# A change to a kernel

A Trainium2 kernel in raw Bass. Each change is traced through the code before it is run; then its result is given, and at the end why.

## The inputs

From the reference program:

~~~python
D_MODEL = 1024
BATCH = 1
SEQ = 512
DEPTH = 2
N_MIXERS = 2
N_ATTN_LAYERS = (DEPTH + 1) // 2
N_RWKV_LAYERS = DEPTH // 2
HEAD_DIM = 64
N_HEADS = D_MODEL // HEAD_DIM
N_META = 16
BLOCK = 128
D_FF = ((-(-8 * D_MODEL // 3)) + 255) // 256 * 256
DECAY_LORA = max(32, int(round(1.8 * D_MODEL ** 0.5 / 32)) * 32)
AAA_LORA = max(32, int(round(1.8 * D_MODEL ** 0.5 / 32)) * 32)
MV_LORA = max(32, int(round(1.3 * D_MODEL ** 0.5 / 32)) * 32)
GATE_LORA = max(32, int(round(0.6 * D_MODEL ** 0.8 / 32)) * 32)
RMS_EPS = 1e-6
GN_EPS = 64e-5
L2_EPS = 1e-12
kernel_name = 'hybrid_stickbreak_rwkv7_block'
_drawn_inputs = setup_inputs
def setup_inputs(seed: int = 0) -> dict:
    key = jax.random.key(seed)
    ks = jax.random.split(key, 32)
    D, H, N, F = D_MODEL, N_HEADS, HEAD_DIM, D_FF
    NA, NR = N_ATTN_LAYERS, N_RWKV_LAYERS
    def nrm(k, shape, scale):
        return jax.random.normal(k, shape, jnp.float32) * scale
    return {
        'x': nrm(ks[0], (BATCH, SEQ, D), 1.0),
        'meta_tokens': nrm(ks[1], (N_META, D), 1.0),
        'attn_norm': 1.0 + nrm(ks[2], (NA, D), 0.05),
        'w_qkv': nrm(ks[3], (NA, D, 3 * D), D ** -0.5),
        'w_o_attn': nrm(ks[4], (NA, D, D), D ** -0.5),
        'rwkv_norm': 1.0 + nrm(ks[5], (NR, D), 0.05),
        'rwkv_mu': jax.random.uniform(ks[6], (NR, 6, D), jnp.float32),
        'w_rkv': nrm(ks[7], (NR, 3, D, D), D ** -0.5),
        'w_o_rwkv': nrm(ks[8], (NR, D, D), D ** -0.5),
        'w0': jax.random.uniform(ks[9], (NR, D), jnp.float32, minval=-6.5, maxval=-1.5),
        'w1': nrm(ks[10], (NR, D, DECAY_LORA), D ** -0.5),
        'w2': nrm(ks[11], (NR, DECAY_LORA, D), DECAY_LORA ** -0.5),
        'a0': nrm(ks[12], (NR, D), 0.1),
        'a1': nrm(ks[13], (NR, D, AAA_LORA), D ** -0.5),
        'a2': nrm(ks[14], (NR, AAA_LORA, D), AAA_LORA ** -0.5),
        'v0': 1.0 + nrm(ks[15], (NR, D), 0.1),
        'v1': nrm(ks[16], (NR, D, MV_LORA), D ** -0.5),
        'v2': nrm(ks[17], (NR, MV_LORA, D), MV_LORA ** -0.5),
        'g1': nrm(ks[18], (NR, D, GATE_LORA), D ** -0.5),
        'g2': nrm(ks[19], (NR, GATE_LORA, D), GATE_LORA ** -0.5),
        'k_k': 0.85 + nrm(ks[20], (NR, D), 0.05),
        'k_a': 1.0 + nrm(ks[21], (NR, D), 0.05),
        'r_k': nrm(ks[22], (NR, H, N), 0.1),
        'ln_x_w': 1.0 + nrm(ks[23], (NR, D), 0.05),
        'ln_x_b': nrm(ks[24], (NR, D), 0.01),
        'ffn_norm': 1.0 + nrm(ks[25], (DEPTH, D), 0.05),
        'w_ffn_in': nrm(ks[26], (DEPTH, D, 2 * F), D ** -0.5),
        'w_ffn_out': nrm(ks[27], (DEPTH, F, D), F ** -0.5),
        'final_norm': 1.0 + nrm(ks[28], (D,), 0.05),
    }
def setup_inputs(seed=0):
    import zlib
    import numpy as np
    out = dict(_drawn_inputs(seed))
    spreads = {}
    factors = {'w1': 2.951,
     'w2': 2.902,
     'a0': 3.776,
     'v0': 72.452,
     'k_k': 2.712,
     'ln_x_w': 2.853,
     'ln_x_b': 8.0,
     'v1': 2.739,
     'v2': 2.753}
    for name, (base, spread) in spreads.items():
        noise = np.random.default_rng([zlib.crc32(name.encode()), seed]).standard_normal(out[name].shape)
        drawn = base * np.exp(spread * noise) if base else spread * noise
        out[name] = jnp.asarray(drawn.astype(out[name].dtype))
    for name, factor in factors.items():
        out[name] = (out[name] * factor).astype(out[name].dtype)
    return out
~~~

## The kernel

This version passes the check below. Parts that the changes do not touch are left out, as marked.

~~~python
import math
import concourse.bass as bass
from concourse import mybir
from concourse.alu_op_type import AluOpType as ALU
from contextlib import ExitStack
F32 = mybir.dt.float32
F32R = mybir.dt.float32r
ACT = mybir.ActivationFunctionType
ds = bass.ds
P = 128
D = 1024
T = 528
META = 16
SEQ = T - META
KT = D // P
# ... lines 16 to 26 left out
CHUNKS = -(-T // C)
TP = CHUNKS * C
PAD = TP - T
# ... lines 30 to 84 left out
def vcol(k, name, which=0):
# ... lines 86 to 88 left out
    rows, _, cols = src.shape
# ... lines 90 to 92 left out
def split_lo(k, j, kt):
    k.nc.vector.tensor_tensor(k.w_lo[j][:, 0:kt, :], k.raw[j][:, 0:kt, :],
                              k.w_hi[j][:, 0:kt, :].bitcast(F32), ALU.subtract).then_inc(k.lo_ready[j].h, 1)
# ... lines 96 to 99 left out
def gemm_sync(k, sp, g, nxt):
# ... lines 101 to 107 left out
    if nxt is not None:
# ... lines 109 to 129 left out
class Attention:
# ... lines 131 to 152 left out
        b.rows = area.tile("rows", [P, 2, P])
# ... lines 154 to 176 left out
    def wait_freed(self, eng, i):
        eng.wait_ge(self.k.psum_free[i % 2].h, i // 2 + 2)
# ... lines 179 to 198 left out
        for n, (name, which) in enumerate(VECTORS):
# ... lines 200 to 279 left out
    def vector(self, dve):
# ... lines 281 to 285 left out
        def low(m):
            dve.wait_ge(self.xh_r.h, m + 1)
            nc.vector.scalar_tensor_tensor(k.x_lo[:, m, :], k.res[:, m, :], gain(m), k.x_hi[:, m, :].bitcast(F32), ALU.mult,
                                           ALU.subtract).then_inc(self.xl_r.h, 1)
# ... lines 290 to 318 left out
        def rest_low(p, hp):
            n = 4 * p + 2 * hp + 1
            dve.wait_ge(self.rhi_r.h, n + 1)
            nc.vector.tensor_tensor(self.part(b.rest_lo[hp], 1), self.part(b.rest[hp], 1),
                                    self.part(b.rest_hi[hp], 1).bitcast(F32), ALU.subtract).then_inc(self.rlo_far.h, 1)
        def later_keys(p, hp):
# ... lines 325 to 327 left out
            for step, (to, width, skip) in enumerate(((2, 16, 128), (1, 144, 128), (0, 272, 128))):
# ... lines 329 to 331 left out
                nc.vector.tensor_tensor(own, own, b.rest[hp][:, at[to + 1]:at[to + 1] + width], ALU.add)\
                    .then_inc(self.add_r.h, 1)
        def sums_low(p, hp):
            dve.wait_ge(self.shi_r.h, 2 * p + hp + 1)
            nc.vector.tensor_tensor(b.sum_lo[hp][:], b.rest[hp][:, 512:SCORES], b.sum_hi[hp][:].bitcast(F32),
                                    ALU.subtract).then_inc(self.slo_r.h, 1)
# ... lines 338 to 358 left out
        for p in range(PAIRS):
# ... lines 360 to 389 left out
            nc.vector.tensor_tensor(b.o_lo[:, p, 0:META], k.psg[:, 1, 0:META], b.o_hi[:, p, 0:META].bitcast(F32), ALU.subtract)
            nc.vector.tensor_tensor(b.o_lo[:, p, META:T], k.psg[:, 0, :], b.o_hi[:, p, META:T].bitcast(F32),
                                    ALU.subtract).then_inc(self.olo_r.h, 1)
            if not last:
                evict(3 * p + 4, 1)
    def gpsimd(self, pool):
# ... lines 396 to 424 left out
        nc.gpsimd.tensor_tensor(b.acc[:], b.sq[0][:], b.sq[1][:], ALU.add).then_inc(self.acc_r.h, 2)
        for m in range(2, KT - 1):
            pool.wait_ge(self.sq_r.h, m + 1)
            pool.wait_ge(self.acc_r.h, m)
            nc.gpsimd.tensor_tensor(b.acc[:], b.acc[:], b.sq[m % 2][:], ALU.add).then_inc(self.acc_r.h, 1)
        for p in range(PAIRS):
            for hp in range(2):
                n = 4 * p + 2 * hp
                pool.wait_ge(self.rhi_r.h, n + 1)
                nc.gpsimd.tensor_tensor(self.part(b.rest_lo[hp], 0), self.part(b.rest[hp], 0),
                                        self.part(b.rest_hi[hp], 0).bitcast(F32), ALU.subtract).then_inc(self.rlo_near.h, 1)
# ... lines 436 to 616 left out
        out.append(Gemm(columns(w_in, (0, KT), lambda i, j, half=half: j * FT + half * FHALF + i), KT, FHALF,
                        fresh=fresh and half == 0))
# ... lines 619 to 633 left out
def unit_products(k, pe, u, rows, spans, x_hi, x_lo, first, last):
    j = u % 2
    for c, (at, size) in enumerate(spans):
# ... lines 637 to 644 left out
class Mlp:
    def __init__(self, k, n, wo, stages, nxt, first):
        self.k, self.n, self.nxt, self.tail, self.first = k, n, nxt, n == 1, first
        self.u0 = 2 * k.bodies
        self.spans = [(0, HALF), (HALF, HALF)] if n == 0 else [(META, SEQ)]
        self.t0 = self.spans[0][0]
        self.size = self.spans[0][1]
# ... lines 652 to 658 left out
        if nxt is not None:
# ... lines 660 to 669 left out
    def psum(self, j):
        return self.k.psg[:, 2 * j:2 * j + len(self.spans), 0:self.size]
# ... lines 672 to 679 left out
    def out_part(self, pe, i, t):
        for c in range(len(self.spans)):
# ... lines 682 to 684 left out
    def wait_done(self, eng, i):
        u = self.u0 + i
        eng.wait_ge(self.k.unit_done[u % 2].h, u // 2 + 1)
    def wait_freed(self, eng, i):
        u = self.u0 + i
        eng.wait_ge(self.k.psum_free[u % 2].h, u // 2 + 2)
# ... lines 691 to 710 left out
    def scalar(self, act, b):
# ... lines 712 to 721 left out
        nc.scalar.activation(self.cols(k.rstd), k.psx[:, 0:len(self.spans), 0:self.size], ACT.Ln, scale=1.0 / D,
# ... lines 723 to 743 left out
    def vector(self, dve, b):
        k, nc = self.k, self.k.nc
        def accumulate(m):
            dve.wait_ge(self.sq_r.h, m + 1)
            if m == 1:
                nc.vector.tensor_tensor(b.acc[:, self.t0:T], b.sq[0][:, self.t0:T], b.sq[1][:, self.t0:T],
                                        ALU.add).then_inc(self.acc_r.h, 2)
            elif m > 1:
                dve.wait_ge(self.acc_r.h, m)
                nc.vector.tensor_tensor(b.acc[:, self.t0:T], b.acc[:, self.t0:T], b.sq[m % 2][:, self.t0:T],
                                        ALU.add).then_inc(self.acc_r.h, 1)
        def accumulate_tail(m, c=0):
            cols = slice(self.t0, T) if self.tail else slice(c * HALF, c * HALF + HALF)
            dve.wait_ge(self.sq_r.h, KT * (1 + c) + m + 1)
            if m == 1:
                nc.vector.tensor_tensor(b.acc[:, cols], b.sq[0][:, cols], b.sq[1][:, cols], ALU.add).then_inc(self.acc_r.h, 2)
            elif m > 1:
                dve.wait_ge(self.acc_r.h, KT + (KT - 1) * c + m)
                nc.vector.tensor_tensor(b.acc[:, cols], b.acc[:, cols], b.sq[m % 2][:, cols], ALU.add).then_inc(self.acc_r.h, 1)
        def low(m):
            dve.wait_ge(self.xh_r.h, m + 1)
            nc.vector.scalar_tensor_tensor(b.x_lo[:, m, self.t0:T], k.res[:, m, self.t0:T], self.gain(m),
                                           b.x_hi[:, m, self.t0:T].bitcast(F32), ALU.mult,
                                           ALU.subtract).then_inc(self.xl_r.h, 1)
        def residual(i, m):
            self.wait_done(dve, i)
            if self.n == 0 and i == 0:
                row = k.res[:, m, :]
                nc.vector.tensor_tensor(row[:, 0:HALF], row[:, 0:HALF], self.bank(i, 0), ALU.add)
                nc.vector.tensor_tensor(row[:, HALF:T], row[:, HALF:T], self.bank(i, 1), ALU.add).then_inc(self.freed(i), 1)
                return
            if self.n == 0 and i == 1:
                row = self.cols(k.res[:, m, :])
                nc.vector.tensor_tensor(row, row, k.psx[:, 0:2, 0:HALF], ALU.add).then_inc(self.freed(i), 1)
                return
            row = self.cols(k.res[:, m, :])
            nc.vector.tensor_tensor(row, row, self.psum(i % 2), ALU.add).then_inc(self.freed(i), 1)
        def residual_half(i, m, c):
            self.wait_done(dve, i)
            row = k.res[:, m, c * HALF:c * HALF + HALF]
            nc.vector.tensor_tensor(row, row, self.bank(i, c), ALU.add).then_inc(self.freed(i), 1)
        def last_halves():
            first = self.nxt
            first.small_low(dve)
            beside = {1: 'N0 N1 M0 N2', 2: 'M1 L0 N3 M2', 3: 'L1 N4 M3 L2', 4: 'N5 M4 L3 N6', 5: 'M5 L4 N7 M6', 6: 'L5 M7 L6 L7'}
            for c in range(2):
                for m in range(KT):
# ... lines 791 to 794 left out
                    ops = beside.get(m, '').split() if c else []
# ... lines 796 to 816 left out
        for half in range(2):
            for r in range(FHALF):
# ... lines 819 to 839 left out
                if r == FHALF - 1:
                    dve.wait_ge(self.mh_r.h, c + 1)
                    nc.vector.tensor_tensor(b.mid_lo[:, r, self.t0:T], b.up[:, self.t0:T],
                                            b.mid_hi[:, r, self.t0:T].bitcast(F32), ALU.subtract).then_inc(self.ml_r.h, 1)
# ... lines 844 to 885 left out
    def next_norm(self, act, b):
        k, nc, first = self.k, self.k.nc, self.nxt
# ... lines 888 to 896 left out
        beside = {1: 'P0 P1 H0', 2: 'P2 H1 P3', 3: 'H2 P4 H3', 4: 'P5 H4 P6', 5: 'H5 P7', 6: 'H6 H7'}
        for c in range(2):
            for m in range(KT):
# ... lines 900 to 909 left out
                if c == 1:
                    for op in beside.get(m, '').split():
# ... lines 912 to 962 left out
    def gpsimd(self, pool, b):
# ... lines 964 to 969 left out
        for half in range(2):
            for r in range(FHALF - 1):
                c = half * FHALF + r
                pool.wait_ge(self.mh_r.h, c + 1)
                nc.gpsimd.tensor_tensor(b.mid_lo[:, r, self.t0:T], b.up[:, self.t0:T],
                                        b.mid_hi[:, r, self.t0:T].bitcast(F32), ALU.subtract).then_inc(self.ml_r.h, 1)
    def tensor(self, pe, b):
# ... lines 977 to 982 left out
        def products(i, rows, x_hi, x_lo, count, spans=None):
            return unit_products(k, pe, self.u0 + i, rows, spans or self.spans, x_hi, x_lo, 0, count - 1)
# ... lines 985 to 990 left out
        for half in range(2):
            for i in range(self.gate_unit(half, 0), self.out_unit(half, 0)):
                u = begin(i)
                if i == KT:
# ... lines 995 to 997 left out
                    for c in range(1, len(self.spans)):
# ... lines 999 to 1001 left out
                    for c in range(len(self.spans)):
# ... lines 1003 to 1005 left out
                    for c, (at, size) in enumerate(self.spans):
# ... lines 1007 to 1012 left out
            for m in range(2 * KT if halved else KT):
                i = self.out_unit(half, m)
                u = begin(i)
                spans = [m // KT] if halved else range(len(self.spans))
                if m == 0:
                    for c in spans:
# ... lines 1019 to 1023 left out
                    for c in spans:
                        done = self.part(pe, i, FHALF - 1, b.mid_hi, b.mid_lo, FHALF, c)
                else:
                    for c in spans:
# ... lines 1028 to 1037 left out
    def part(self, pe, i, t, x_hi, x_lo, count, c):
        k, (at, size) = self.k, self.spans[c]
# ... lines 1040 to 1046 left out
        k, first = self.k, self.first
# ... lines 1048 to 1082 left out
def mlp_first(k, att, wo, stages, nxt, r):
# ... lines 1084 to 1086 left out
    arr = 4 * KT * TP
    mids, rows = Area(k.nc, r.base + 4 * arr, r.put_base), Area(k.nc, r.base + 2 * arr, r.base + 3 * arr)
# ... lines 1089 to 1092 left out
def mlp_last(k, wo, stages, out, r):
# ... lines 1094 to 1096 left out
    row, arr, mid = 4 * T, 4 * KT * TP, 4 * FHALF * T
# ... lines 1098 to 1125 left out
    for n, (first, second, rank) in LORA.items():
# ... lines 1127 to 1131 left out
    for n, which in (('r', 0), ('k', 1), ('v_big', 2)):
# ... lines 1133 to 1135 left out
def real(t, m):
    return t[:, ds(m, 1), PAD:TP].rearrange("p o (a b) -> p (o a) b", a=2)
def row(t, m, cols=slice(None)):
    return t[:, ds(m, 1), cols].rearrange("p o t -> p (o t)")
def repeated(t, width):
    rows, parts, _ = t.shape
    return t[:, :, 0:width].rearrange("p t (o l) -> p t o l", o=1).broadcast_to([rows, parts, P // width, width])
# ... lines 1143 to 1156 left out
V2, W2, G1, A1, A2 = 2, 11, 14, 20, 22
V_UNITS = (0, 1, 3, 4, 5, 6, 7, 8)
# ... lines 1159 to 1161 left out
MIX_V, MIX_W, MIX_K, MIX_G, MIX_A, MIX_R = (KT * n for n in range(6))
class Front:
    def __init__(self, k, d, r, mus, lora, u0):
        self.k, self.d, self.r, self.u0 = k, d, r, u0
        mixed = [('v', 2), ('w', 3), ('k', 1), ('g', 5), ('a', 4), ('r', 0)]
        self.mu = [mus[n] for n, _ in mixed]
        self.omu = [which for _, which in mixed]
# ... lines 1169 to 1172 left out
        for second, name in ((V2, 'v'), (W2, 'w'), (A2, 'a')):
# ... lines 1174 to 1177 left out
        for units, name in ((V_UNITS, 'v_big'), (K_UNITS, 'k'), (R_UNITS, 'r')):
            for m, i in enumerate(units):
                self.srcs[i] = lora[name].src(m // 2, m % 2)
        (self.const_r, self.rs_r, self.pads_r, self.xn_r, self.part_r, self.mix_r, self.hi_r, self.even_r, self.odd_r,
         self.spilled, self.vf_in, self.hid_h, self.hid_l, self.turn_d, self.turn_r, self.v_step,
         self.sq_r, self.sums_d, self.spread_d, self.clip_r, self.root_r, self.norm_r, self.ka_r, self.kk_r, self.gh_hi,
         self.small_in, self.small_r, self.small_d) = (
            k.sem("f_" + n) for n in (
                "const", "rstd", "pads", "h", "part", "mixed", "x_hi", "lo_even", "lo_odd", "spilled", "v_first_in",
                "hid_hi", "hid_lo", "second", "second_read", "v_step", "k_sq", "k_sums", "spread", "clip", "root",
# ... lines 1188 to 1194 left out
    def small_low(self, dve):
        self.small_lo(dve, 0)
# ... lines 1197 to 1200 left out
    def small_lo(self, dve, n):
        r, width = self.r, self.widths[n]
        dve.wait_ge(self.small_r.h, 2 * n + 1)
        self.k.nc.vector.tensor_tensor(by_width(r.small_lo[n][:], width), repeated(r.small_raw[n], width),
                                       by_width(r.small_hi[n][:].bitcast(F32), width), ALU.subtract).then_inc(self.small_r.h, 1)
# ... lines 1206 to 1209 left out
    def dest(self, n):
# ... lines 1211 to 1214 left out
        return r.b_hi[:, m, :], low[:, m, PAD:TP]
    def wait_done(self, eng, i):
        u = self.u0 + i
        eng.wait_ge(self.k.unit_done[u % 2].h, u // 2 + 1)
    def wait_freed(self, eng, i):
        u = self.u0 + i
        eng.wait_ge(self.k.psum_free[u % 2].h, u // 2 + 2)
# ... lines 1222 to 1225 left out
    def spans(self, n):
        return [(META, SEQ)] if n >= MIX_R else [(0, HALF), (HALF, HALF)]
    def wait_low(self, eng, n):
        eng.wait_ge((self.odd_r if n % 2 else self.even_r).h, KT // 2 + n // 2 + 1)
    def wait_low_half(self, eng, m, c):
        eng.wait_ge((self.odd_r if m % 2 else self.even_r).h, c * KT // 2 + m // 2 + 1)
# ... lines 1232 to 1245 left out
    def mix_half(self, dve, m, c):
# ... lines 1247 to 1250 left out
        self.k.nc.vector.scalar_tensor_tensor(tmp, self.r.xn[:, m, self.cols(c)], self.mu[0](m), tmp, ALU.mult,
                                              ALU.add).then_inc(self.mix_r.h, 1)
# ... lines 1253 to 1256 left out
    def low_half(self, dve, m, c):
        hi, lo = self.dest(m)
        dve.wait_ge(self.hi_r.h, KT * c + m + 1)
        self.k.nc.vector.tensor_tensor(lo[:, self.cols(c)], self.r.tmp[m][:, self.cols(c)], hi[:, self.cols(c)].bitcast(F32),
                                       ALU.subtract).then_inc((self.odd_r if m % 2 else self.even_r).h, 1)
    def weights_hi(self, act, i):
        if i in (V2, W2, A2):
            act.wait_ge(self.small_in.h, 16 * {V2: 5, W2: 6, A2: 7}[i])
        if i in self.narrow:
            k, j, u, width = self.k, (self.u0 + i) % 2, self.u0 + i, self.narrow[i]
            act.wait_ge(k.raw_loaded[j].h, 16 * (u // 2 + 1))
            act.wait_ge(k.unit_done[j].h, u // 2)
            k.nc.scalar.activation(by_width(k.w_hi[j][:, 0:KT, :], width), repeated(k.raw[j][:, 0:KT, :], width), ACT.Copy)\
                .then_inc(k.hi_ready[j].h, 1)
            return
        unit_hi(self.k, act, self.u0 + i, KT)
    def weights_lo(self, dve, i):
        k, j = self.k, (self.u0 + i) % 2
        if i == V2:
            dve.wait_ge(k.hi_ready[j].h, (self.u0 + i) // 2 + 1)
            k.nc.vector.tensor_tensor(k.w_hi[j][C:P, 0:KT, :], k.raw[j][C:P, 0:KT, :],
                                      k.w_hi[j][C:P, 0:KT, :].bitcast(F32), ALU.subtract).then_inc(k.lo_ready[j].h, 1)
            return
        if i in self.narrow:
            width = self.narrow[i]
            dve.wait_ge(k.hi_ready[j].h, (self.u0 + i) // 2 + 1)
            k.nc.vector.tensor_tensor(by_width(k.w_lo[j][:, 0:KT, :], width), repeated(k.raw[j][:, 0:KT, :], width),
                                      by_width(k.w_hi[j][:, 0:KT, :].bitcast(F32), width), ALU.subtract)\
                .then_inc(k.lo_ready[j].h, 1)
            return
        unit_lo(k, dve, self.u0 + i, KT)
    def part(self, act, n):
        m = n % KT
        self.wait_low(act, n - AHEAD)
        self.k.nc.scalar.activation(self.r.tmp[n % AHEAD][:], self.r.xn[:, m, 1:T + 1], ACT.Copy,
                                    scale=self.r.omu[:, self.omu[n // KT], m:m + 1]).then_inc(self.part_r.h, 1)
    def mix(self, dve, n):
        m, tmp = n % KT, self.r.tmp[n % AHEAD]
        dve.wait_ge(self.part_r.h, KT + n + 1)
        self.k.nc.vector.scalar_tensor_tensor(tmp[:], self.r.xn[:, m, 0:T], self.mu[n // KT](m), tmp[:], ALU.mult,
                                              ALU.add).then_inc(self.mix_r.h, 1)
    def high(self, act, n):
        if n == MIX_W:
            act.wait_ge(self.spilled.h, 16)
        if n == MIX_G:
            act.wait_ge(self.small_d.h, 2)
        if n in (MIX_K, MIX_A, MIX_R):
            self.wait_done(act, {MIX_K: V_UNITS[-1], MIX_A: G1 + 1, MIX_R: K_UNITS[-1]}[n])
        act.wait_ge(self.mix_r.h, KT + n + 1)
        self.k.nc.scalar.activation(self.dest(n)[0], self.r.tmp[n % AHEAD][:], ACT.Copy).then_inc(self.hi_r.h, 1)
    def low(self, eng, n):
        hi, lo = self.dest(n)
        eng.wait_ge(self.hi_r.h, KT + n + 1)
        eng.tensor_tensor(lo, self.r.tmp[n % AHEAD][:], hi.bitcast(F32), ALU.subtract)\
            .then_inc((self.odd_r if n % 2 else self.even_r).h, 1)
    def sync(self, sp):
        k, r = self.k, self.r
        for i in range(2, FRONT_UNITS):
            unit_load(k, sp, self.u0 + i, self.srcs[i], KT)
            if i in (V2, W2, A2):
                rank = self.srcs[i].shape[0]
                for at in range(rank, P, rank):
                    sp.dma_start(k.raw[(self.u0 + i) % 2][at:at + rank, 0:KT, :], self.srcs[i]).then_inc(self.small_in.h, 16)
            if i == 3:
                sp.wait_ge(self.rs_r.h, 2)
                sp.dma_start(r.kk_in[:, :, PAD:TP], k.v_first).then_inc(self.vf_in.h, 16)
                sp.dma_start(k.res_kept, k.res[:]).then_inc(self.spilled.h, 16)
    def scalar(self, act):
        k, r, nc = self.k, self.r, self.k.nc
        def second(which, out, bias):
            for m in range(KT):
                if m < KT - 1:
                    act.wait_ge(self.turn_d.h, (KT - 1) * which + m + 1)
                else:
                    self.wait_done(act, (V2, W2, A2)[which])
                nc.scalar.activation(real(out, m), k.psx[:, 2 * (m % 2):2 * (m % 2) + 2, 0:HALF], ACT.Sigmoid,
                                     bias=bias(m)).then_inc(self.turn_r.h, 1)
        def evict(out, units, m):
            self.wait_done(act, units[m])
            nc.scalar.activation(real(out, m), halves(k, (self.u0 + units[m]) % 2), ACT.Copy)\
# ... lines 1337 to 1345 left out
        def v_copy(m):
            self.wait_done(act, V_UNITS[m])
            nc.scalar.activation(real(r.vv, m), halves(k, (self.u0 + V_UNITS[m]) % 2), ACT.Copy)\
                .then_inc(self.freed(V_UNITS[m]), 1)
        def r_evict(m):
            i = R_UNITS[m]
            self.wait_done(act, i)
            nc.scalar.activation(r.rr[:, m, C:TP], k.psg[:, 2 * ((self.u0 + i) % 2), :], ACT.Copy)\
# ... lines 1354 to 1358 left out
        def k_evict(m):
            act.wait_ge(self.v_step.h, 3 * m + 3)
            evict(r.kk_in, K_UNITS, m)
        def square(m):
            if m >= 2:
                act.wait_ge(self.sums_d.h, m - 1)
            self.wait_freed(act, K_UNITS[m] if m else W2)
            nc.scalar.activation(r.sq[m % 2][:].rearrange("p (a b) -> p a b", a=2), real(r.kk_in, m), ACT.Square,
                                 scale=vcol(k, 'k_k')(m)).then_inc(self.sq_r.h, 1)
        def key_scale(m):
            if m >= 2:
                act.wait_ge(self.kk_r.h, 2 * (m - 1))
            act.wait_ge(self.turn_r.h, 2 * KT + m + 1)
            nc.scalar.activation(r.ka[m % 2], r.aa[:, m, PAD:TP], ACT.Identity, scale=vcol(k, 'k_a')(m),
                                 bias=r.omka[:, m:m + 1]).then_inc(self.ka_r.h, 1)
        def parts(first, last):
            for n in range(first, last + 1):
                self.part(act, n)
        def highs(first, last):
            for n in range(first, last + 1):
                self.high(act, n)
        self.part_half(act, 0, 1)
        self.part_half(act, 1, 1)
        for m in range(KT):
            self.high_half(act, m, 1)
            if m + 2 < KT:
                self.part_half(act, m + 2, 1)
        nc.scalar.preload_act_table_set("sigmoid_and_others")
        hidden_v()
# ... lines 1388 to 1423 stand in the diff
        k_evict(0)
        parts(24, 27)
        self.weights_hi(act, 12)
        k_evict(1)
        second(1, r.gs, vcol(k, 'w0'))
        self.weights_hi(act, 13)
        square(0)
        highs(24, 27)
        parts(28, 29)
        self.weights_hi(act, 14)
        k_evict(2)
        parts(30, 31)
        highs(28, 31)
        self.weights_hi(act, 15)
        k_evict(3)
        square(1)
        self.weights_hi(act, 16)
        gate_hidden(0)
        square(2)
        parts(32, 35)
        self.weights_hi(act, 17)
        gate_hidden(1)
        square(3)
        highs(32, 35)
        self.weights_hi(act, 18)
        k_evict(4)
        square(4)
        parts(36, 39)
        self.weights_hi(act, 19)
        k_evict(5)
        square(5)
        highs(36, 39)
        self.weights_hi(act, 20)
        k_evict(6)
        square(6)
        parts(40, 47)
        self.weights_hi(act, 21)
        highs(40, 43)
        k_evict(7)
        highs(44, 47)
        square(7)
        hidden_a()
        self.weights_hi(act, 22)
        self.weights_hi(act, 23)
        r_evict(0)
        second(2, r.aa, vcol(k, 'a0'))
        self.weights_hi(act, 24)
# ... lines 1471 to 1474 left out
        self.weights_hi(act, 25)
# ... lines 1476 to 1479 left out
        self.weights_hi(act, 26)
        r_evict(2)
        key_scale(2)
        key_scale(3)
        self.weights_hi(act, 27)
        r_evict(3)
        key_scale(4)
        key_scale(5)
        self.weights_hi(act, 28)
        r_evict(4)
        key_scale(6)
        key_scale(7)
        self.weights_hi(act, 29)
        nc.scalar.preload_act_table_set("natural_log_exp_and_others")
        act.wait_ge(self.norm_r.h, 2)
        nc.scalar.activation(r.ch.w_ext[:, :, 1:C + 1], r.gs[:, :, 0:C], ACT.Exp, scale=DECAY)
        nc.scalar.activation(r.ch.w_inv[:], r.gs[:, :, 0:C], ACT.Exp, scale=-DECAY).then_inc(r.ch.exps.h, 1)
        r_evict(5)
        r_evict(6)
        r_evict(7)
    def vector(self, dve):
        k, r, nc = self.k, self.r, self.k.nc
        def mixed(*ns):
            for n in ns:
                self.mix(dve, n)
        def lowered(*ns):
# ... lines 1506 to 1520 stand in the diff
                part = r.hid_s[at:at + rank, :].rearrange("p (a b) -> p a b", a=2)
                last = nc.vector.tensor_tensor(part, ps[at:at + rank], part.bitcast(F32), ALU.subtract)
            last.then_inc(done, 1)
        def key_unit(m):
            dve.wait_ge(self.spread_d.h, m + 1)
            nc.vector.scalar_tensor_tensor(real(r.xn, m), real(r.kk_in, m), vcol(k, 'k_k')(m),
                                           k.psx[:, 2 * (m % 2):2 * (m % 2) + 2, 0:HALF], ALU.mult,
                                           ALU.mult).then_inc(self.kk_r.h, 1)
            dve.wait_ge(self.ka_r.h, m + 1)
            nc.vector.tensor_tensor(real(r.kk_in, m), real(r.kk_in, m), r.ka[m % 2].rearrange("p (a b) -> p a b", a=2),
                                    ALU.mult).then_inc(self.kk_r.h, 1)
        def running(m):
            if m == 0:
                dve.wait_ge(self.turn_r.h, 2 * KT)
            done = nc.vector.tensor_tensor_scan(r.gs[:, m, :], r.reset[:], r.gs[:, m, :], 0.0, ALU.mult, ALU.add)
            if m == KT - 1:
                done.then_inc(self.norm_r.h, 1)
        self.normalize_half(dve, 0, 1)
        self.normalize_half(dve, 1, 1)
        self.mix_half(dve, 0, 1)
        for m in range(2, KT):
            self.normalize_half(dve, m, 1)
            self.mix_half(dve, m - 1, 1)
            self.low_half(dve, m - 2, 1)
        self.mix_half(dve, KT - 1, 1)
        self.low_half(dve, KT - 2, 1)
# ... lines 1547 to 1582 stand in the diff
        self.weights_lo(dve, 11)
        mixed(24, 25, 26, 27)
        self.weights_lo(dve, 12)
        self.weights_lo(dve, 13)
        lowered(24, 26)
        mixed(28, 29)
        self.weights_lo(dve, 14)
        mixed(30, 31)
        lowered(28, 30)
        self.weights_lo(dve, 15)
        dve.wait_ge(self.pads_r.h, 5)
        running(0)
        running(1)
        self.weights_lo(dve, 16)
        mixed(32, 33, 34, 35)
        self.weights_lo(dve, 17)
        lowered(32, 34)
        running(2)
        self.weights_lo(dve, 18)
        mixed(36, 37, 38, 39)
        self.weights_lo(dve, 19)
        lowered(36, 38)
        running(3)
        self.weights_lo(dve, 20)
        mixed(*range(40, 48))
        self.weights_lo(dve, 21)
        lowered(40, 42, 44, 46)
# ... lines 1610 to 1625 left out
        nc.vector.tensor_tensor(r.ghid_lo, r.ghid[:, 0, :], r.ghid_hi[:, 0, :].bitcast(F32), ALU.subtract)
        for at in (G_REST, 3 * G_REST):
            part = slice(at, at + G_REST)
            nc.vector.tensor_tensor(r.ghid_hi[part, 1, :], r.ghid[part, 1, :], r.ghid_hi[part, 1, :].bitcast(F32), ALU.subtract)
# ... lines 1630 to 1640 left out
        nc.vector.memset(r.ch.w_ext[:, :, 0:1], 1.0).then_inc(self.v_step.h, 1)
        dve.wait_ge(self.v_step.h, 3 * KT + 1)
# ... lines 1643 to 1646 left out
    def gpsimd(self, pool):
# ... lines 1648 to 1650 left out
        nc.gpsimd.tensor_scalar(r.omu[:], k.vec[:, at:at + 6, :], -1.0, 1.0, ALU.mult, ALU.add).then_inc(self.const_r.h, 1)
        nc.gpsimd.tensor_scalar(r.omka[:], k.vec[:, n, :], -1.0, 1.0, ALU.mult, ALU.add)
        nc.gpsimd.memset(r.heads[:], 0.0).then_inc(k.pads.h, 1)
        pool.wait_ge(k.pads.h, 1)
        nc.gpsimd.memset(r.heads[0:HD, 0:HD], 1.0)
        nc.gpsimd.memset(r.heads[HD:P, HD:P], 1.0).then_inc(k.pads.h, 1)
        pool.wait_ge(k.pads.h, 2)
        nc.gpsimd.memset(r.pick[:], 1.0).then_inc(k.pads.h, 1)
        nc.gpsimd.memset(r.put[:], 1.0).then_inc(k.pads.h, 1)
        pool.wait_ge(k.pads.h, 4)
        nc.gpsimd.affine_select(out=r.pick[:], in_=r.pick[:], compare_op=ALU.is_ge, fill=0.0, base=0,
                                pattern=[[2 * HD, KT], [-HD, H]], channel_multiplier=1).then_inc(k.pads.h, 1)
        nc.gpsimd.affine_select(out=r.put[:], in_=r.put[:], compare_op=ALU.is_ge, fill=0.0, base=0,
                                pattern=[[2 * HD, KT], [1, P]], channel_multiplier=-HD).then_inc(k.pads.h, 1)
        pool.wait_ge(k.pads.h, 6)
        nc.gpsimd.affine_select(out=r.pick[:], in_=r.pick[:], compare_op=ALU.is_ge, fill=0.0, base=HD - 1,
                                pattern=[[-2 * HD, KT], [HD, H]], channel_multiplier=-1).then_inc(k.pads.h, 1)
        nc.gpsimd.affine_select(out=r.put[:], in_=r.put[:], compare_op=ALU.is_ge, fill=0.0, base=HD - 1,
                                pattern=[[-2 * HD, KT], [-1, P]], channel_multiplier=HD).then_inc(k.pads.h, 1)
        pool.wait_ge(k.pads.h, 8)
        chunk_masks(k, r.ch, pool)
        pool.wait_ge(self.rs_r.h, 1)
        nc.gpsimd.memset(r.xn[:, :, 0:1], 0.0).then_inc(self.pads_r.h, 1)
        pool.wait_ge(self.rs_r.h, 2)
        nc.gpsimd.memset(r.reset[:], 1.0).then_inc(k.pads.h, 1)
        pool.wait_ge(k.pads.h, 9)
        nc.gpsimd.memset(r.reset[:].rearrange("p (c t) -> p c t", t=C)[:, :, 0:1], 0.0)
        for t in (r.aa, r.vv, r.kk_in, r.gs):
# ... lines 1679 to 1684 stand in the diff
            pool.wait_ge(self.kk_r.h, 2 * m + 1)
            pool.wait_ge(self.ka_r.h, m + 1)
            done = nc.gpsimd.tensor_tensor(r.aa[:, m, PAD:TP], r.aa[:, m, PAD:TP], r.xn[:, m, PAD:TP], ALU.mult)
        done.then_inc(k.pads.h, 1)
        pool.wait_ge(k.pads.h, 10)
        pool.wait_ge(r.ch.exps.h, 1)
        pool.wait_ge(self.sums_d.h, KT)
        pool.wait_ge(self.kk_r.h, 2 * KT)
        nc.gpsimd.tensor_tensor(r.ch.bk[:, :, 0, :], r.aa[:, :, 0:C], r.ch.w_inv[:], ALU.mult)
        nc.gpsimd.tensor_tensor(r.ch.bk[:, :, 1, :], r.kk_in[:, :, 0:C], r.ch.w_inv[:], ALU.mult)
    def tensor(self, pe, second_sums):
        k, r, nc = self.k, self.r, self.k.nc
        def begin(i):
            u = self.u0 + i
# ... lines 1699 to 1711 stand in the diff
            begin(i)
            for c in range(len(self.spans(first))):
                for t in range(KT):
                    row_products(i, first + t, c)
        def unit_by_rows(i, first):
            begin(i)
            for t in range(KT):
                self.wait_low(pe, first + t)
                for c in range(len(self.spans(first))):
                    row_products(i, first + t, c)
        def second_begin(i):
            u = self.u0 + i
            pe.wait_ge(k.lo_ready[u % 2].h, u // 2 + 1)
            pe.sem_inc(k.psum_free[u % 2].h, 1)
        def second_row(i, which, m):
            j = (self.u0 + i) % 2
            s = KT * which + m
            if s >= 2:
                pe.wait_ge(self.turn_r.h, s - 1)
            for half in range(2):
                cols = slice(half * HALF, half * HALF + HALF)
                parts = (k.w_hi[j],) if i == V2 else (k.w_hi[j], k.w_lo[j])
                for w in parts:
                    done = nc.tensor.matmul(k.psx[:, 2 * (m % 2) + half, 0:HALF], w[:, m, :], r.hid_s[:, cols],
# ... lines 1736 to 1752 stand in the diff
            w_hi, w_lo = r.small_hi[which], r.small_lo[which]
            for a, (w, x) in enumerate(((w_hi, hi), (w_hi, lo), (w_lo, hi))):
                done = nc.tensor.matmul(k.psx[:, 2 + c, 0:HALF], w[:, t, :], x[:, at:at + size],
                                        start=t == 0 and a == 0, stop=t == KT - 1 and a == 2)
            if t == KT - 1 and c == 1:
                done.then_inc(self.small_d.h, 1)
        def head_sums(*ms):
            for m in ms:
                pe.wait_ge(self.sq_r.h, m + 1)
                if m == 0:
                    pe.wait_ge(self.turn_r.h, 2 * KT)
                for half in range(2):
                    done = nc.tensor.matmul(k.psx[0:H, half, 0:HALF], r.pick[:, m, :],
                                            r.sq[m % 2][:, half * HALF:(half + 1) * HALF], start=m == 0, stop=m == KT - 1)
                done.then_inc(self.sums_d.h, 1)
        def spread(*ms):
            for m in ms:
                if m == 0:
                    pe.wait_ge(self.turn_r.h, 3 * KT)
                    pe.wait_ge(self.norm_r.h, 1)
                elif m >= 2:
                    pe.wait_ge(self.kk_r.h, 2 * m - 3)
                for half in range(2):
                    done = nc.tensor.matmul(k.psx[:, 2 * (m % 2) + half, 0:HALF], r.put[:, m, :],
                                            r.n16[:, half * HALF:(half + 1) * HALF], start=True, stop=True)
# ... lines 1778 to 1784 left out
        for i in V_UNITS[0:2]:
            begin(i)
            for t in range(KT):
                row_products(i, t, 0)
        for t in range(KT):
            self.wait_low_half(pe, t, 1)
            small_row(0, t, 1)
            row_products(V_UNITS[0], t, 1)
        for t in range(KT):
            row_products(V_UNITS[1], t, 1)
        pe.wait_ge(self.hid_l.h, 1)
        unit_beside(V_UNITS[2], MIX_V, V2, 0)
        for i in V_UNITS[3:]:
            unit(i, MIX_V)
        pe.wait_ge(self.turn_r.h, KT)
# ... lines 1800 to 1810 left out
        unit_by_rows(G1, MIX_G)
        unit(G1 + 1, MIX_G)
# ... lines 1813 to 1838 left out
def chunk_masks(k, ch, pool):
# ... lines 1840 to 1842 left out
    for t, value in fills:
        nc.gpsimd.memset(t[:], value).then_inc(ch.mk.h, 1)
# ... lines 1845 to 1847 left out
        rows = slice(C * hp, C * hp + C)
# ... lines 1849 to 1870 left out
def chunk_stage(k, r, g2, wo):
    nc = k.nc
    with ExitStack() as tmp:
# ... lines 1874 to 1923 left out
        def steps(eng, step):
# ... lines 1925 to 1930 left out
        with nc.Block() as block:
# ... lines 1932 to 1943 left out
            def _(act):
# ... lines 1945 to 1947 left out
                def copy_v(n):
                    nc.scalar.activation(vc[:, :, 1, :], chunk(r.vv, n), ACT.Copy).then_inc(vc_r.h, 1)
# ... lines 1950 to 2008 left out
            def _(pool):
                def products(n):
# ... lines 2011 to 2014 left out
                    nc.gpsimd.tensor_tensor(bk[:, :, 1, :], chunk(r.kk_in, n), ch.w_inv[:], ALU.mult).then_inc(bk_r.h, 1)
# ... lines 2016 to 2020 left out
                nc.gpsimd.tensor_tensor(r.center, r.center, k.ident[:], ALU.add)
# ... lines 2022 to 2026 left out
            def _(dve):
                def products(n, p):
# ... lines 2029 to 2032 left out
                    else:
                        nc.vector.tensor_tensor(ar[p][:, :, 0, :], chunk(r.xn, n), ch.w_ext[:, :, 0:C], ALU.mult)
                        nc.vector.tensor_tensor(ar[p][:, :, 1, :], chunk(r.rr, n), ch.w_ext[:, :, 1:C + 1],
# ... lines 2036 to 2038 left out
                def first_xt(n, p):
# ... lines 2040 to 2044 left out
                    nc.vector.tensor_tensor(odd, odd, eye_cols(1), ALU.add).then_inc(xt_r.h, 1)
                def first_xs(n):
# ... lines 2047 to 2050 left out
                    nc.vector.tensor_tensor(even, even, eye_cols(0), ALU.add).then_inc(xs_r.h, 1)
# ... lines 2052 to 2057 left out
                def next_xt(n, p, e):
                    dve.wait_ge(dx_d.h, level_count(n, e))
                    if e == levels - 1:
                        for rows in (slice(0, HC), slice(C, C + HC)):
                            part = xt[p][rows, :, HC:C]
                            last = nc.vector.tensor_tensor(part, part, dt_ps[rows, :, :], ALU.subtract)
                        last.then_inc(xt_r.h, 1)
                    else:
                        w = 2 ** (e + 1)
                        part = block_cols_of_pairs(xt[p][:], w, 1)
                        nc.vector.tensor_tensor(part, part, dt_ps.rearrange("p m (g w) -> p m g w", w=w),
                                                ALU.subtract).then_inc(xt_r.h, 1)
                def next_xs(n, e):
                    w = 2 ** (e + 1)
                    if e == levels - 2:
                        nc.vector.tensor_tensor(xs[:, :, 0:w], xs[:, :, 0:w], dx_ps[:, :, 0:w], ALU.subtract)\
                            .then_inc(xs_r.h, 1)
                    elif e < levels_of(n) - 1:
                        part = block_cols_of_pairs(xs[:], w, 0)
                        nc.vector.tensor_tensor(part, part, dx_ps.rearrange("p m (g w) -> p m g w", w=w),
                                                ALU.subtract).then_inc(xs_r.h, 1)
# ... lines 2079 to 2095 left out
                def step(c, q, chain, prep, ahead):
                    n, p = c + 1, 1 - q
                    if c == 0:
                        dve.wait_ge(g_split.h, 1)
                        nc.vector.tensor_tensor(r.g_lo[:], r.g_raw[:, 0], r.g_hi[:, 0].bitcast(F32), ALU.subtract)
                        nc.vector.tensor_tensor(r.g_hi[C:P, 1], r.g_raw[C:P, 1], r.g_hi[C:P, 1].bitcast(F32),
                                                ALU.subtract).then_inc(g_split.h, 1)
# ... lines 2103 to 2106 left out
                    if chain:
                        dve.wait_ge(av_r.h, c + 1)
                        if c:
                            dve.wait_ge(w_d.h, c)
                            nc.vector.scalar_tensor_tensor(wt[:], wy_ps, -1.0, av[q][:], ALU.mult, ALU.subtract)\
# ... lines 2112 to 2137 left out
                    if chain and prep:
                        dve.wait_ge(s_d.h, c + 1)
                        nc.vector.tensor_tensor(ch.state[:], ch.state[:], s_ps, ALU.add).then_inc(s_step.h, 1)
# ... lines 2141 to 2152 left out
            def _(pe):
# ... lines 2154 to 2191 left out
                def quads(n, p, half, parts=(0, 1)):
                    if half == 0 and parts[0] == 0:
                        pe.wait_ge(uvv_r.h, n + 1)
                    elif half == 1 and parts[0] == 0:
                        pe.wait_ge(arm_r.h, 2 * n + 1)
                    first = half * KT + parts[0] * KT // 2
                    size = P if n else C
                    for h, m, rows in heads[first:first + len(parts) * KT // 2]:
# ... lines 2200 to 2202 left out
                    if parts[-1] == 1:
# ... lines 2204 to 2211 left out
                def times_x(n, p, e, beside=None):
# ... lines 2213 to 2218 left out
                    for m in range(KT):
                        if beside is not None:
                            for h, _, rows in heads[2 * m:2 * m + 2]:
                                beside(m, rows)
# ... lines 2223 to 2351 left out
def rwkv_arrays(k):
# ... lines 2353 to 2362 left out
    r.gs, r.aa, r.rr, r.xn, r.vv, r.kk_in = (area.tile(n, [P, KT, TP]) for n in ("gs", "aa", "rr", "xn", "vv", "kk_in"))
    r.free = area.at
    first = Area(k.nc, r.free, SBUF_END)
# ... lines 2366 to 2369 left out
    r.tmp = [r.aa[:, q, PAD:TP] for q in range(AHEAD)]
    r.hid = area.tile("hid", [P, T])
    r.reset = area.tile("reset", [P, TP])
# ... lines 2373 to 2387 left out
    r.small_lo = [k.nc.alloc_sbuf_tensor_at(f"{n}1_lo", [P, KT, P], F32R, offset=at)
# ... lines 2389 to 2395 left out
    r.b_lo = [k.nc.alloc_sbuf_tensor_at(f"x_b_lo{n}", [P, KT, TP], F32R, offset=r.base + 2 * n * 4 * KT * TP) for n in range(2)]
    rows = k.res[:].rearrange("p a b -> p (a b)")
# ... lines 2398 to 2402 left out
class Output:
    def __init__(self, k, r):
# ... lines 2405 to 2410 left out
        self.late = slice(C, TP)
# ... lines 2412 to 2436 left out
    def vector(self, dve):
        k, r, nc = self.k, self.r, self.k.nc
        lnw, lnb, rk = vcol(k, 'ln_x_w'), vcol(k, 'ln_x_b'), vcol(k, 'r_k')
        def product(m):
            if m >= 2:
                dve.wait_ge(self.sums_d.h, m - 1)
            nc.vector.scalar_tensor_tensor(self.prod[m % 2], r.rr[:, m, self.late], rk(m), r.kk_in[:, m, self.late], ALU.mult,
                                           ALU.mult).then_inc(self.prod_r.h, 1)
        def finish(m):
# ... lines 2446 to 2450 left out
            nc.vector.scalar_tensor_tensor(self.u[q], self.u[q], lnb(m), self.bon[q], ALU.add, ALU.add)\
# ... lines 2452 to 2456 left out
        def low(m):
            dve.wait_ge(self.xh_r.h, m + 1)
            nc.vector.tensor_tensor(k.x_lo[:, m, META:T], self.fin[m % 2], k.x_hi[:, m, META:T].bitcast(F32), ALU.subtract)\
# ... lines 2460 to 2462 left out
        for m in range(KT):
            q = m % 2
            dve.wait_ge(self.sums_d.h, m + 1)
            nc.vector.tensor_tensor(self.bon[q], self.bonus[q], r.vv[:, m, self.late], ALU.mult).then_inc(self.bon_r.h, 1)
# ... lines 2467 to 2528 left out
~~~

## The check

Each version is built for the chip and then run in the instruction-level simulator with its race detector on. The run must end, and the outputs must be finite and agree with the reference within bounds. A version can fail by a data race, a semaphore race, a deadlock, NaN or inf, wrong values, a read of memory that it has not written, or a refusal by the build. The simulator fills memory that was never written with NaN and refuses most reads of bytes that still belong to an earlier tile.

## Change 1, to the kernel above

~~~diff
--- before.py
+++ after.py
@@ -1388,36 +1388,35 @@
         v_copy(0)
         self.weights_hi(act, 2)
         parts(8, 9)
+        self.weights_hi(act, 3)
         v_copy(1)
-        self.weights_hi(act, 3)
-        parts(10, 11)
         second(0, r.rr, vcol(k, 'v0'))
         self.weights_hi(act, 4)
+        parts(10, 11)
         highs(8, 11)
         parts(12, 13)
+        self.weights_hi(act, 5)
         v_copy(2)
-        self.weights_hi(act, 5)
         self.small_hi(1)
         parts(14, 15)
         highs(12, 13)
+        self.weights_hi(act, 6)
         v_copy(3)
-        self.weights_hi(act, 6)
         highs(14, 15)
         parts(16, 18)
+        self.weights_hi(act, 7)
         v_copy(4)
-        self.weights_hi(act, 7)
         parts(19, 21)
+        self.weights_hi(act, 8)
         v_copy(5)
-        self.weights_hi(act, 8)
         parts(22, 23)
+        self.weights_hi(act, 9)
         v_copy(6)
-        self.weights_hi(act, 9)
-        highs(16, 19)
+        self.weights_hi(act, 10)
+        v_copy(7)
+        highs(16, 23)
         act.wait_ge(self.small_d.h, 2)
         nc.scalar.activation(r.hid[:].rearrange("p (a b) -> p a b", a=2), self.small_ps(), ACT.Tanh).then_inc(self.hid_h.h, 1)
-        v_copy(7)
-        self.weights_hi(act, 10)
-        highs(20, 23)
         act.wait_ge(self.hid_h.h, 2)
         nc.scalar.activation(r.hid_s[:], r.hid[:], ACT.Copy).then_inc(self.hid_h.h, 1)
         self.weights_hi(act, 11)
@@ -1506,15 +1505,6 @@
             for n in ns:
                 self.low(nc.vector, n)
                 self.low(nc.vector, n + 1)
-        def v_evict(m):
-            first, out = r.kk_in[:, m, PAD:TP], r.vv[:, m, PAD:TP]
-            self.wait_freed(dve, V_UNITS[m] if m else V2)
-            nc.vector.tensor_tensor(first, first, out, ALU.subtract).then_inc(self.v_step.h, 1)
-            dve.wait_ge(self.turn_r.h, m + 1)
-            dve.wait_ge(self.v_step.h, 3 * m + 1)
-            nc.vector.tensor_tensor(first, first, r.rr[:, m, PAD:TP], ALU.mult).then_inc(self.v_step.h, 1)
-            dve.wait_ge(self.v_step.h, 3 * m + 2)
-            nc.vector.tensor_tensor(out, out, first, ALU.add).then_inc(self.v_step.h, 1)
         def hidden_low(index, rank, ps, done):
             dve.wait_ge(self.hid_h.h, index + 1)
             for at in range(rank, P, 2 * rank):
@@ -1547,36 +1537,25 @@
         self.low_half(dve, KT - 1, 1)
         hidden_low(0, LORA['v'][2], self.small_ps(), self.hid_l.h)
         self.weights_lo(dve, 2)
-        mixed(8, 9)
+        mixed(8)
         self.weights_lo(dve, 3)
-        mixed(10, 11)
-        dve.wait_ge(self.vf_in.h, 16)
-        v_evict(0)
+        mixed(9, 10, 11)
         self.weights_lo(dve, 4)
-        v_evict(1)
         lowered(8, 10)
         mixed(12, 13)
         self.weights_lo(dve, 5)
-        v_evict(2)
         mixed(14, 15)
         lowered(12)
+        self.small_lo(dve, 1)
         self.weights_lo(dve, 6)
-        self.small_lo(dve, 1)
-        v_evict(3)
         lowered(14)
         mixed(16, 17, 18)
         self.weights_lo(dve, 7)
-        v_evict(4)
-        mixed(19, 20, 21)
+        mixed(19, 20, 21, 22, 23)
         self.weights_lo(dve, 8)
-        v_evict(5)
-        mixed(22, 23)
         self.weights_lo(dve, 9)
-        lowered(16, 18)
-        v_evict(6)
         self.weights_lo(dve, 10)
-        lowered(20, 22)
-        v_evict(7)
+        lowered(16, 18, 20, 22)
         dve.wait_ge(self.hid_h.h, 3)
         nc.vector.tensor_tensor(r.hid_s[C:P, :], r.hid[C:P, :], r.hid_s[C:P, :].bitcast(F32), ALU.subtract)\
             .then_inc(self.hid_l.h, 1)
@@ -1679,6 +1658,16 @@
             if t is r.gs:
                 pool.wait_ge(self.small_d.h, 1)
             nc.gpsimd.memset(t[:, :, 0:PAD], 0.0).then_inc(self.pads_r.h, 1)
+        pool.wait_ge(self.vf_in.h, 16)
+        for m in range(KT):
+            first, value = r.kk_in[:, m, PAD:TP], r.vv[:, m, PAD:TP]
+            self.wait_freed(pool, V_UNITS[m] if m else V2)
+            nc.gpsimd.tensor_tensor(first, first, value, ALU.subtract).then_inc(self.v_step.h, 1)
+            pool.wait_ge(self.turn_r.h, m + 1)
+            pool.wait_ge(self.v_step.h, 3 * m + 1)
+            nc.gpsimd.tensor_tensor(first, first, r.rr[:, m, PAD:TP], ALU.mult).then_inc(self.v_step.h, 1)
+            pool.wait_ge(self.v_step.h, 3 * m + 2)
+            nc.gpsimd.tensor_tensor(value, value, first, ALU.add).then_inc(self.v_step.h, 1)
         pool.wait_ge(self.mix_r.h, 7 * KT)
         nc.gpsimd.memset(r.xn[:, :, 0:PAD], 0.0).then_inc(self.pads_r.h, 1)
         for m in range(KT):
@@ -1699,13 +1688,15 @@
             pe.wait_ge(k.lo_ready[u % 2].h, u // 2 + 1)
             pe.wait_ge(k.psum_free[u % 2].h, u // 2 + 1)
             return u % 2
-        def row_products(i, n, c):
+        def row_products(i, n, c, beside=None, each=3):
             j, t = (self.u0 + i) % 2, n % KT
             hi, lo = self.dest(n)
             at, size = self.spans(n)[c]
             for a, (w, x) in enumerate(((k.w_hi[j], hi), (k.w_hi[j], lo), (k.w_lo[j], hi))):
                 done = nc.tensor.matmul(k.psg[:, 2 * j + c, 0:size], w[:, t, :], x[:, at:at + size],
                                         start=t == 0 and a == 0, stop=t == KT - 1 and a == 2)
+                if beside is not None and a % each == each - 1:
+                    beside()
             if t == KT - 1 and c == len(self.spans(n)) - 1:
                 done.then_inc(k.unit_done[j].h, 1)
         def unit(i, first):
@@ -1736,17 +1727,19 @@
                                             start=w is parts[0], stop=w is parts[-1])
             done.then_inc(self.turn_d.h if m < KT - 1 else k.unit_done[j].h, 1)
         def unit_beside(i, first, s, which):
+            rows = iter(range(2, KT))
+            each = 3 if len(self.spans(first)) > 1 else 1
+            def beside():
+                for m in rows:
+                    second_row(s, which, m)
+                    return
             second_begin(s)
             second_row(s, which, 0)
             second_row(s, which, 1)
             begin(i)
-            m = 2
             for c in range(len(self.spans(first))):
                 for t in range(KT):
-                    row_products(i, first + t, c)
-                    if m < KT:
-                        second_row(s, which, m)
-                        m += 1
+                    row_products(i, first + t, c, beside, each)
         def small_row(which, n, c):
             t, (hi, lo) = n % KT, self.dest(n)
             at, size = self.spans(n)[c]
~~~

### Trace

1. The diff, in order.
 - `scalar`: each `weights_hi` moves ahead of the neighbouring `v_copy`. `parts(10, 11)` moves behind `second(0, ...)`. `highs(16, 23)` is joined and placed after `v_copy(7)`.
 - `vector`, `v_evict` removed: it touched `kk_in`, `vv`, `rr`, `v_step`, `turn_r`, `psum_free` and `vf_in`.
 - `vector`, order: `mixed`, `lowered` and `small_lo` are regrouped.
 - `gpsimd`: the same three operations per row now run on Pool, after the pad memsets.
 - `tensor`: `row_products` takes a `beside` callback, and `unit_beside` draws `second_row` 2 to 7 from it (banks of `psx` beside `psg`).

2. Does the new ScalarE order deadlock? Before `second(0)`, ScalarE needs V units 0 and 1 done for its copies, and `weights_hi(3)` waits for unit 1. VectorE reaches `weights_lo(3)` after `mixed(8)`, whose part comes from `parts(8, 9)`, already issued. PE then starts V2 and unit 3. The rows need only `turn_r` from `second(0)`, and `mixed(9, 10, 11)` waits for parts that follow `second(0)`. No cycle.

3. Middle trip: `weights_lo(8)` follows `mixed(..., 22, 23)`. `parts(22, 23)` follows `weights_hi(8)` (unit 6 done) and `v_copy(5)`, which is unit 6. Unit 6 needs `weights_lo(6)`, issued earlier. The tmp slots are rows of `aa`, so `AHEAD` is at most 8; with 8, part 23 waits for low 15, given by `lowered(14)`. Last: `weights_hi(10)` waits for unit 8, which needs `weights_lo(8)`, already ahead of `weights_lo(9)`. `highs(16, 23)` waits for unit 8 and for mixes already issued. Closed.

4. PE. With two spans `each` is 3, so `a % 3 == 2` fires once per `row_products`, as before. With one span `each` is 1, so three rows go beside each tile and the six are spent after two tiles. The iterator stops at m = 7, so `unit_done` for s is incremented once. `second_row` writes `psx` and the group in flight is in `psg`, so neither start flag clears the other's bank. Row m still waits `turn_r >= s - 1` before reusing its pair of banks. Closed.

5. Pool legality. `first`, `value` and `r.rr[...]` are all SBUF, and the PSUM copy stays with ScalarE. Row 0 waits on `V2`'s count in `psum_free`, needing both `v_copy(0)` and PE's `sem_inc`; later rows wait on the copy's own unit. `vf_in >= 16` covers `kk_in`, and `turn_r >= m + 1` covers `rr` row m. The chain inside a row waits on 3m+1 and 3m+2. Inputs are ordered.

6. Could VectorE's single late `v_step` increment satisfy a wait meant for Pool? Its memset of `w_ext` comes with the end of `vector`. Whether the key units stand before it is in left-out lines. If they do, they wait on `spread_d`, which follows all head sums, `square(7)` and `k_evict(7)`, hence count 24. `dve.wait_ge(self.v_step.h, 3 * KT + 1)` needs all 25. Nothing printed makes this a fault.

7. Pool's other duties: `pads_r` reaches 5 before the new loop, so `dve.wait_ge(self.pads_r.h, 5)` is not held up by it. The loop needs only V-stage events. No deadlock.

8. Who overwrites what Pool now reads? `kk_in` row m is overwritten by `k_evict(m)`, which waits `v_step >= 3m + 3`. Closed. The other operand is `rr` row m, read by the multiply that brings `v_step` to 3m+2. Who writes `rr` next?

9. The arrays lie in order `gs, aa, rr, xn, vv, kk_in`, each 4·KT·TP bytes per partition. `r.b_lo` is placed at `r.base + 2 * n * 4 * KT * TP`: `b_lo[0]` lies on `gs`, `b_lo[1]` on `rr`. The choice inside `dest` is left out, but printed uses narrow it. `MIX_W` waits for `spilled` and `MIX_G` for W's `small_d`, while K waits for V, A for G and R for K. So W, G and A share one high buffer, and W's wait on the spill of `res` fits `b_hi`. When W's lows are written, `rr` still holds what `second(0, r.rr, ...)` put there for the `v_step` multiplies, so they are in `gs`. G's lows come after `second(1, r.gs, ...)` has put live decay values in `gs`, which `running` then scans. So G's lows, `n` = 24 to 31, belong in `rr`.

10. Is a G low ordered after Pool's read of the same row? Formerly both were on VectorE: `v_evict(7)` stood before `lowered(24, 26)`, and `v_evict`'s own wait for `v_step` 3m+2 placed each read ahead of the overwrite. Now `low(24..27)` on VectorE writes `rr` rows 0 to 3 after only `eng.wait_ge(self.hi_r.h, KT + n + 1)`. ScalarE issues `highs(24, 27)` after `k_evict(0)` and `k_evict(1)`, hence `v_step >= 6`. That covers Pool rows 0 and 1. Row 2's multiply is count 8 and row 3's is count 11, and neither is waited for.

11. Next group: `highs(28, 31)` follows `k_evict(2)`, so `v_step >= 9`. `low(28)` to `low(31)` write rows 4 to 7, whose multiplies give counts 14, 17, 20 and 23. Uncovered again.

12. Does another path carry the order? Pool's printed signals here are `pads_r` (5, before the loop), `v_step` and, after the loop, `k.pads`. Printed `v_step` waits are `k_evict` on ScalarE, Pool's own and VectorE's final one. VectorE from `hid_l` through `weights_lo(11)`, `mixed(24, ...)` and `lowered(24, 26)` has no wait on Pool. PE's omitted lines could hold one, but the printed ones do not. The `turn_r` and `psum_free` waits order Pool after ScalarE, not VectorE after Pool.

13. Timing softens this only on values: the Trainium skill's GPSIMD page gives about 2.6 cycles per element for a two-input operation, roughly 1.1 µs per 528 columns. Pool probably keeps pace with the V units and finishes before the G lows. The bytes may come out right, but the engines synchronise only through semaphores, so the write-after-read pair stays unordered.

14. Weighing. The ScalarE, VectorE and PE reorderings close, the Pool operands are legal and the `kk_in` handover is guarded. The `rr` handover lost its ordering with the move off VectorE: Pool's read of rows 2 to 7 against VectorE's G lows. It rests on `dest` selecting `b_lo[1]` for G, inferred from what is live. The forecast is that the race detector reports this pair on `rr`.

Verdict before the run: it fails with a data race (chance of passing: 21 in 100).

### Result

The version failed with a data race.

~~~text
RaceCondition: Single-core race (core 0)
WRITE(x_b_lo1_109) without proper synchronization with prior op READ(rr_79) which is Pool instruction #126, but this WRITE is only synchronized with Pool instructions through #124.
Prior Instruction I-3460 :  PL TensorTensor wait:S[f_v_step]>=7 out=[dt.float32@kk_in_82_set+1200:[[4608, 128], [1, 528]]] in=[dt.float32@kk_in_82_set+1200:[[4608, 128], [1, 528]], dt.float32@rr_79_set+1200:[[4608, 128], [1, 528]]] op=AluOpType.mult  update:S[f_v_step]++1
Current Instruction I-3055 : DVE TensorTensor wait:S[f_x_hi]>=35 out=[dt.float32r@x_b_lo1_109_set+1200:[[4608, 128], [1, 528]]] in=[dt.float32@aa_78_set+1200:[[4608, 128], [1, 528]], dt.float32@x_b_hi_107_set+1056:[[4224, 128], [1, 528]]] op=AluOpType.subtract  update:S[f_lo_even]++1
~~~

## Trying a fix

Step 10 found this fault: Pool #126, waiting `f_v_step` >= 7, is row 2's multiply; the VectorE write waiting `f_x_hi` >= 35 is `low(26)`, covered only through #124. One wait for all 24 `v_step` counts before `lowered(24, 26)` also covers step 11's rows.

~~~diff
--- before.py
+++ after.py
@@ -1564,4 +1564,5 @@
         self.weights_lo(dve, 12)
         self.weights_lo(dve, 13)
+        dve.wait_ge(self.v_step.h, 3 * KT)
         lowered(24, 26)
         mixed(28, 29)
~~~

Count 24 comes from Pool's row 7 add, so every Pool read of `rr` precedes the G lows and everything later on VectorE. Pool needs only V copies, `second(0, ...)` and `vf_in`, none of which waits for these lows, so no cycle appears. The only other increment of `v_step`, VectorE's memset, follows the wait. The remaining risk is another ordering in left-out lines that the removed `v_evict` waits carried. Chance of passing: 85 in 100.

The patched version passed the check.

The run confirms that the added wait closes the reported race, and the check reports no second one; it was not run on a chip. The forecast's "Pool needs only V copies" leaves out `second_begin`'s `pe.sem_inc` for row 0 and the `small_d` wait before the loop. The patch cures the fault but over-orders: every G low waits for all eight rows. A wait for `3 * (n % KT) + 2` in `low`, on G only, would order each low after its own row's read.

## Why change 1 failed

The deciding rule is in the Trainium skill's overview: the engines run in parallel and synchronize only through semaphores. In the passing kernel VectorE's own waits in `v_evict` and its program order protected each `rr` row. A chip has the same write-after-read hazard, though timing may hide it there (not run).

The trace in hindsight. The forecast was right, and steps 9 and 10 decided it. Step 1 is loose twice, without effect on the finding: `weights_hi(2)` stays behind `v_copy(0)`, and the `vf_in` wait stood before `v_evict(0)`, not inside `v_evict`. Step 2 is wrong for one part: `mixed(9, 10, 11)` waits also for part 9, which `parts(8, 9)` gives before `second(0, ...)`; parts 10 and 11 follow it, and there is still no cycle. Step 12 is false in "Pool's printed signals here are `pads_r` (5, before the loop), `v_step` and, after the loop, `k.pads`": a further `pads_r` increment follows the loop, making 6. No printed VectorE wait uses it, so the finding stands. Step 9 inferred `dest` from live ranges because its lines are left out; the result settles that G's low goes to `x_b_lo1`. Step 6 rested on left-out lines, and step 12 left PE's omitted lines open. The message shows that no hidden path covers the pair, and the patched version passed with that order supplied.

To carry over. When reads of a buffer move to another engine, find every later write to its bytes, also through an alias, and check that each such write on another engine is ordered, by a semaphore wait or a chain of them, after the last moved read of those bytes, for every row and not only the first ones.
